# A change to a kernel

A Trainium2 kernel in raw Bass. Each change is traced through the code before it is run; then its result is given, and at the end why.

## The inputs

From the reference program:

~~~python
D_MODEL = 1024
BATCH = 1
SEQ = 1024
DEPTH = 1
DEC_BATCH = 8
DEC_SEQ = 1
PAST_LEN = 8192
PAGE_SIZE = 128
MLA_HEADS = 8
MLA_NOPE = 64
MLA_ROPE = 32
MLA_VDIM = 64
Q_LORA = 384
KV_LORA = 256
HG_HEADS = 4
HG_DK = 128
HG_DV = 128
HG_CHUNK = 32
MLA_WIDTH = MLA_HEADS * MLA_VDIM
HG_QK = HG_HEADS * HG_DK
HG_WIDTH = HG_HEADS * HG_DV
MIX_WIDTH = MLA_WIDTH + HG_WIDTH
OFF_CKV = Q_LORA
OFF_KR = OFF_CKV + KV_LORA
OFF_HG = OFF_KR + MLA_ROPE
IN_COLS = OFF_HG + 2 * HG_QK + 2 * HG_WIDTH
MEM_TOKENS = 256
MEM_HEADS = 4
MEM_HDIM = 128
D_FF = 2816
CONV_W = 3
Q_BLOCK = 128
ROPE_BASE = 10000.0
EPS = 1e-6
kernel_name = 'hybrid_mla_hgrn2_decode_step'
~~~

The reference program's inputs, by name, type and shape:

~~~text
x_prompt: float32 [1, 1024, 1024]
x_sample: float32 [8, 1, 1024]
mem_prompt: float32 [1, 256, 1024]
cache_ckv: float32 [1, 640, 128, 256]
cache_krope: float32 [1, 640, 128, 32]
page_table: int32 [8, 64]
cache_mem_k: float32 [1, 8, 256, 4, 128]
cache_mem_v: float32 [1, 8, 256, 4, 128]
state_hgrn: float32 [1, 8, 4, 128, 128]
state_conv: float32 [1, 8, 2, 2816]
norm_mix: float32 [1, 1024]
w_in: float32 [1, 1024, 2720]
norm_q: float32 [1, 384]
norm_kv: float32 [1, 256]
w_uq: float32 [1, 384, 8, 96]
w_uk: float32 [1, 256, 8, 64]
w_uv: float32 [1, 256, 8, 64]
hg_lb_raw: float32 [2, 512]
norm_hg: float32 [1, 128]
w_out: float32 [1, 1024, 1024]
norm_memx: float32 [1, 1024]
norm_mem: float32 [1, 1024]
w_mq: float32 [1, 1024, 4, 128]
w_mk: float32 [1, 1024, 4, 128]
w_mv: float32 [1, 1024, 4, 128]
w_mo: float32 [1, 4, 128, 1024]
norm_ffn: float32 [1, 1024]
w_up: float32 [1, 1024, 5632]
conv_w: float32 [1, 3, 2816]
conv_b: float32 [1, 2816]
w_down: float32 [1, 2816, 1024]
norm_final: float32 [1024]
~~~

## The kernel

This version passes the check below. Parts that the changes do not touch are left out, as marked.

~~~python
from contextlib import ExitStack
import numpy as np
import concourse.bass as bass
from concourse import mybir
ALU = mybir.AluOpType
ACT = mybir.ActivationFunctionType
AX = mybir.AxisListType.X
F32 = mybir.dt.float32
F32R = mybir.dt.float32r
I32 = mybir.dt.int32
U32 = mybir.dt.uint32
P = 128
# ... lines 13 to 15 left out
NT = T // P
# ... lines 17 to 22 left out
H = 8
# ... lines 24 to 54 left out
def build_program(nc, i, o):
    ctx = ExitStack()
    with ctx:
# ... lines 58 to 132 left out
        QK4, = place(A0, A1, ("QK4", [P, H // 2, 4, TT], F32))
# ... lines 134 to 138 left out
        ckl1 = at("ckl1", [P, TT], F32R, A0 + (2 * H - 1) * TT * 4)
# ... lines 140 to 146 left out
        rc1, rk1, KRT0, KPT0, KPT1, qlatR, qlat, qr = place(
            XT0, W0, *page(1), ("KRT0", [P, 512], F32), *[(f"KPT{n}", [P, 1024], F32) for n in (0, 1)],
            ("qlatR", [P, 2 * KV * 2, NS, H], F32), ("qlat", [P, KV, NS, H], F32), ("qr", [P, NS, H], F32))
# ... lines 150 to 158 left out
        wukT = at("wukT", [P, H, KVL], F32, XT0 + (GP * (KVL + ROPE) + 512) * 4)
# ... lines 160 to 164 left out
        nMx, snew, wnew, expd = dsm[0:NS, 104:136], dsm[0:NS, 136:144], dsm[0:NS, 168:200], dsm[0:NS, 200:328]
# ... lines 166 to 236 left out
        trig_in, wuv_in, ckv_out, kr_out = sem("trig_in"), sem("wuv_in"), sem("ckv_out"), sem("kr_out")
# ... lines 238 to 241 left out
        def use(key, banks, by):
            before = [last_of[b] for b in banks if b in last_of]
            stream = "r" if by[0] == "r" else "d"
            nth[stream] += 1
            nth[by] += 1
            uses[key] = (nth[stream], banks, by, nth[by], before, stream)
            for b in banks:
                last_of[b] = (by, nth[by])
# ... lines 250 to 260 left out
        def emptied(eng, key):
            eng.wait_ge(freed[uses[key][2]], uses[key][3])
# ... lines 263 to 267 left out
        def scores_of(n):
            q, b = units[n][0], uses[("S", n)][1][0]
# ... lines 270 to 292 left out
        for p2 in range(H // 2):
            job(("un", p2), KQ, [(64 * n, cols(w_uq, h * QK, h * QK + NOPE)) for n, h in enumerate((2 * p2, 2 * p2 + 1))])
# ... lines 295 to 298 left out
        for p2 in range(H // 2):
            job(("uk", p2), KV, [(0, cols(w_uk, p2 * P, p2 * P + P))])
# ... lines 301 to 321 left out
            f0, f1 = FPARTS[n][0], FPARTS[n][-1] + 1
            job(("down", n, c), f1 - f0, [(0, cols(w_down[f0 * P:f1 * P], c * P, c * P + P))])
        for kind, what in ffn_order():
            if kind == "up":
                for m, name in enumerate(("a", "b")):
                    job((name, what), KD, [(0, cols(w_up, m * FF + what * P, m * FF + what * P + P))])
                    if what in (NF - 3, NF - 2):
                        down_job(last, 2 * (what - NF + 3) + m)
            elif what[0] < last or what[1] >= 4:
                down_job(*what)
        def in_last(name):
            return name[0] == "down" and name[1] == last
        ring_jobs = [j for j in range(len(jobs)) if not in_last(jobs[j][0])]
        ring_place = {j: n for n, j in enumerate(ring_jobs)}
        def wtile(ring, at_, k):
            return ring[at_ % 2][:, 0:k * P].rearrange("p (k m) -> p k m", k=k)
        def weights(j):
            name, k = jobs[j][0], jobs[j][1]
            if in_last(name):
                c = name[2]
                if c < 4:
                    return lasth[c][:, :, :], lastl[c][:, :, :]
                home, part = (ring_place[job_no[("a", NF - 1)]] + (c - 4) // 2) % 2, slice(512 * (c % 2), 512 * (c % 2) + 512)
                return tuple(ring[home][:, part].rearrange("p (k m) -> p k m", k=4) for ring in (whi, wlo))
            return wtile(whi, ring_place[j], k), wtile(wlo, ring_place[j], k)
        hi_before, ss_before, a_, b_ = {}, {}, 0, 0
        for name, n in (("mix", KD), ("q", KQ), ("memx", KD), ("mem", KD), ("ffn", KD), ("final", KD)):
            hi_before[name], ss_before[name] = a_, b_
            a_, b_ = a_ + n, b_ + (1 if name == "mix" else n - 1)
        X_ACT = (0, 2, 4, 6, 7, 8)
        for n in range(NT + 1):
            if n == 4:
                use("cst", [2], "v")
            for half in range(2):
                use(("x", n, half), [(2 * n + half) % 8], "s" if half == 0 and n in X_ACT else "v")
        use("scv", [2], "v")
        use("idx", [0], "v")
        rec_bank = [0]
        def use_rec(key, by):
            rec_bank[0] ^= 1
            use(key, [6 + rec_bank[0]], by)
        def plan_recurrence(h):
            use_rec(("tk", h, 0), "rs"), use_rec(("tk", h, 1), "rs")
            use_rec(("a", h, 0), "rv")
            use_rec(("tv", h, 0), "rs"), use_rec(("tv", h, 1), "rs")
            use_rec(("a", h, 1), "rv")
            for half in range(2):
                for c in range(4):
                    use_rec(("u", h, half, c), "rs")
            use_rec(("ts", h), "rv")
            use_rec(("o", h, 0), "rv")
            use_rec(("ot", h, 0), "rv")
            use_rec(("sk", h, 0), "rv"), use_rec(("sk", h, 1), "rv")
            use_rec(("so", h, 0), "rv"), use_rec(("so", h, 1), "rv")
            use_rec(("o", h, 1), "rv")
            use_rec(("ot", h, 1), "rv")
            use_rec(("sot", h), "rv")
        for h in range(HG):
            for name in ("f", "g", "q", "i"):
                use_dense((name, h))
                if (name, h) == ("f", 0):
                    use_stat("stat_mix")
            plan_recurrence(h)
        for name in (("cq", 0), ("cq", 1), ("cq", 2), ("ckv", 0)):
            use_dense(name)
        use_stat("stat_q")
        use_dense(("ckv", 1))
        use_dense("kr")
        use_dense(("un", 0), "s")
        use("stat_kv", [6, 7], "s")
        use_dense(("un", 1), "s")
        use(("stat_kv", "samples"), [6], "s")
        for p2 in range(2, H // 2):
            use_dense(("un", p2), "s")
        for g in range(2):
            use_dense(("ur", g)), use_dense(("us", g))
        for p2 in range(H // 2):
            use_dense(("uk", p2), "s")
        rows_out = [("ckvo", 0), ("ckvo", 2), ("ckvo", 4), ("ckvo", 6), "kro", "ckvs", "krs"]
        for n in range(NT):
# ... lines 402 to 411 stand in the diff
        value_bank = {n: 6 + k % 2 for k, n in enumerate(value_units)}
        def value_unit(n):
            return n if n in value_bank else n + 1
        def turn_bank(n, half):
            return 4 + (n % 2 if units[n][0] < 2 else half)
        def plan_s(n):
            use(("S", n), [2 * (n % 2)] if units[n][0] < 2 else [2 * (n % 2), 2 * (n % 2) + 1], "es")
        plan_s(0), plan_s(1)
        for n, (q, heads) in enumerate(units):
            if n + 2 < len(units):
                plan_s(n + 2)
            for half in range(1 if q < 2 else 2):
                use(("pt", n, half), [turn_bank(n, half)], "sv"[half])
            if n - 1 in value_bank:
# ... lines 426 to 440 stand in the diff
        def turned(n):
            return PTr[buffer_of(n)]
        def plan_parts(g):
            use(("pp", g, 0), [0, 1], "s")
            use(("pp", g, 1), [2, 3], "s")
        plan_parts(0)
        use(("ps", 0), [4], "s")
        for g in range(GT):
            use(("gpt", g), [7], "s")
            if g + 1 < GT:
                plan_parts(g + 1)
            else:
                use("m1", [4], "v")
                use("m2", [0], "v")
            use(("go", g), [6], "s")
            if g + 1 < GT:
                use(("ps", g + 1), [4 + (g + 1) % 2], "s")
        use("fin", [6, 7], "v")
        use("lt", [6], "v")
        use("oT", [7], "v")
        for c in range(KD):
            use_dense(("out", c))
        for h in range(MH):
            if h in (1, 2):
                for half in range(2):
                    use(("mx", h - 1, half), [6 + half], "sv"[half])
            use_dense(("mq", h))
            if h == 0:
                use_stat("stat_memx")
        use("stat_mem", [6], "s")
        for n, name in enumerate(("mk", "mv")):
            for h in range(MH):
                use((name, h), [(4 * n + h) % 6], "v")
        for m in range(2):
            use(("mko", m), [6 + m], "s")
        for m in range(2):
            use(("mvt", m), [m], "s")
        use("qs", [2], "v")
        munits = [(q, hp) for q in range(NT) for hp in range(MH // 2)]
        def plan_ms(n):
            use(("ms", n), [n % 2], "ms")
        plan_ms(0), plan_ms(1)
        for n in range(len(munits)):
            if n + 2 < len(munits):
                plan_ms(n + 2)
            use(("mpt", n), [2 + n % 2], "s")
            if n:
                use(("mpo", n - 1), [4 + (n - 1) % 2], "v")
            if n == 12:
                use("sct", [6], "s")
            elif n == 13:
                use("spt", [7], "v")
            elif n == 14:
                use("spv", [6, 7], "v")
        use(("mpo", len(munits) - 1), [4 + (len(munits) - 1) % 2], "v")
        use("spo", [0], "v")
        sample_at = {4 + b: b for b in range(NS)}
        for c in range(KD):
            use_dense(("mo", c))
        for kind, what in ffn_order():
            if kind == "up":
                use_dense(("a", what))
                if what == 0:
                    use_stat("stat_ffn")
                use_dense(("b", what))
            elif what[0] < last:
                use_dense(("down", *what))
        end_banks, end_uses = [*uses[("a", NF - 1)][1], 6, 7, *uses[("b", NF - 1)][1]], [0]
        def use_end(key, by):
            use(key, [end_banks[end_uses[0] % 8]], by)
            end_uses[0] += 1
        def plan_y(n):
            use_end(("y", n, 0), "s"), use_end(("y", n, 1), "v")
        for c in range(KD):
            use_end(("end", 0, c), "v")
        for f in range(0, NF, 4):
            use_end(("tail", f), "s")
        for cc in (1, 2):
            for c in range(KD):
                use_end(("end", cc, c), "v")
# ... lines 521 to 562 left out
        def _(sp):
# ... lines 564 to 574 left out
            for j in range(2, len(jobs)):
                load_weight(sp, j)
                if j == job_no[("out", 1)]:
                    sp.dma_start(wuv[:, :, :], cols(w_uv, 0, H * VD)).then_inc(wuv_in, 16)
# ... lines 579 to 590 left out
                if j == job_no[("uk", H // 2 - 1)]:
                    sp.wait_ge(rstd_new, 3)
                    sp.dma_start(wuk[:, :, :], cols(w_uk, 0, H * NOPE)).then_inc(wuk_in, 16)
# ... lines 594 to 616 left out
                if j == job_no[("us", 1)]:
                    sp.wait_ge(rstd_new, 3)
                    sp.dma_start(wuv[:, :, :], cols(w_uv, 0, H * VD)).then_inc(wuv_in, 16)
# ... lines 620 to 627 left out
            for sm, n in ((sb_out, HG), (hst_out, HG), (ckv_out, 2), (kr_out, 2), (mk_out, 1), (mv_out, 1), (tail_out, 2), (cs_out, 1)):
# ... lines 629 to 639 left out
        def _(gp):
# ... lines 641 to 659 left out
            def load_pages(g):
                if g == 0:
                    emptied(gp, "idx")
                    gp.wait_ge(xt_out, 16)
                    gp.wait_ge(w_split, job_no[("uk", H // 2 - 1)] + 1)
                    full(gp, ("uk", H // 2 - 1))
                elif 2 <= g < SLOTS - 1:
                    full(gp, ("S", pair_end[g - 2]))
                elif g == SLOTS - 1:
                    full(gp, ("po", len(units) - 1))
# ... lines 670 to 695 left out
        def _(pe):
# ... lines 697 to 835 left out
                elif slot == 14:
                    hg_out(h, 0)
                elif slot == 19:
                    hg_turn_out(h, 0)
                elif slot == 20:
                    hg_sample_update(h)
                elif slot == 23:
                    hg_sample_out(h)
                elif slot == 26:
                    hg_out(h, 1)
                elif slot == 30:
                    hg_turn_out(h, 1)
                elif slot == 31:
                    hg_sample_turn_out(h)
            for h in range(HG):
                for n, name in enumerate(("f", "g", "q", "i")):
                    dense((name, h), XH, XL, mix_ready, then=lambda t: recurrence(h - 1, 8 * n + t) if h
                          else sample_sums("mix") if (name, t) == ("g", 0) else None)
                    if (name, h) == ("f", 0):
                        prompt_sums("mix")
            for n, name in enumerate((("cq", 0), ("cq", 1), ("cq", 2), ("ckv", 0))):
                dense(name, XH, XL, mix_ready, then=lambda t: recurrence(HG - 1, 8 * n + t))
            dense(("ckv", 1), XH, XL, mix_ready, then=lambda t: prompt_sums("q") if t == 2 else sample_sums("q") if t == 4 else None)
            dense("kr", XH, XL, mix_ready)
            def q_ready(t):
                pe.wait_ge(lo_done, hi_before["q"] + t + 1)
            for p2 in range(H // 2):
                dense(("un", p2), cqh, cql, q_ready, then=lambda t: prompt_sums("kv") if (p2, t) == (1, 0) else sample_sums("kv") if (p2, t) == (2, 0) else None)
            for g in range(2):
                dense(("ur", g), cqh, cql, q_ready)
                dense(("us", g), cqh, cql, q_ready)
            for p2 in range(H // 2):
                dense(("uk", p2), ckh, ckl, lambda t: pe.wait_ge(kv_lo, t + 1))
            pe.wait_ge(wuv_in, 16)
            for n in range(NT):
                key = ("v", n)
                begin(key)
                for c in range(KV):
                    ins = pe.matmul(bank(key), ckvT[:, c, n * P:n * P + P], wuv[:, c, :], start=(c == 0), stop=(c == KV - 1))
                end(ins)
                if n < 4:
                    turn(("ckvo", 2 * n), [ckvT[:, c, m * P:m * P + P] for m in (2 * n, 2 * n + 1) for c in range(KV)])
                elif n == 4:
                    begin("kro")
                    for m in range(NT):
                        ins = pe.transpose(bank("kro")[:, m * ROPE:m * ROPE + ROPE], trig[96:P, m * P:m * P + P], ident[96:P, 96:P])
                    end(ins)
                elif n == 5:
                    turn("ckvs", [ckvT[:, c, T:TT] for c in range(KV)])
                elif n == 6:
                    begin("krs")
                    end(pe.transpose(bank("krs")[0:NS, 0:ROPE], trig[96:P, T:TT], ident[96:P, 96:P]))
            def attention_scores(n):
                q, heads = units[n]
                key = ("S", n)
                begin(key)
                w = (q + 1) * P
                for hh, h in enumerate(heads):
                    for c0 in range(0, w, 512):
                        c1 = min(w, c0 + 512)
                        if len(heads) == 1:
                            out = bank(key, c0 // 512)[:, 0:c1 - c0]
                        else:
                            out = scores_of(n)[:, hh, 0:w]
                        ins = pe.matmul(out, q_of(h)[0:QK, q * P:q * P + P], k_of(h)[0:QK, c0:c1], start=True, stop=True)
                end(ins)
            def turn_probabilities(n):
                q, heads = units[n]
                pe.wait_ge(p_new, n + 1)
                if len(heads) == 1:
                    for half in range(2):
                        turn(("pt", n, half), [Pr[n % 2][:, m * P:m * P + P] for m in range(4 * half, min(q + 1, 4 * half + 4))])
                else:
                    tiles = [[Pr[n % 2][:, 512 * hh + m * P:512 * hh + m * P + P] for m in range(q + 1)] for hh in range(2)]
                    if q < 2:
                        turn(("pt", n, 0), tiles[0] + tiles[1])
                    else:
                        for hh in range(2):
                            turn(("pt", n, hh), tiles[hh])
            def pair_values(n):
# ... lines 916 to 923 stand in the diff
                    for hh, h in enumerate(heads):
                        r = 64 * hh
                        ins = pe.matmul(PS[r:r + 64, uses[key][1][0], 0:P], V[:, m, h * VD:h * VD + VD], turned(n)[:, 4 * hh + m, :],
                                        start=(m == 0), stop=(m == q), skip_group_check=True)
                end(ins)
            def attention_values(n):
                q, (h,) = units[n]
                key = ("po", n)
                begin(key)
                for m in range(q + 1):
                    for hh in range(2):
                        if m % 4 == 0:
                            emptied(pe, ("pt", n + hh - 1, m // 4))
                        r, c = 64 * hh, (h - 1 + hh) * VD
                        ins = pe.matmul(PS[r:r + 64, uses[key][1][0], 0:P], V[:, m, c:c + VD], turned(n + hh - 1)[:, m, :],
# ... lines 939 to 944 stand in the diff
                    attention_values(n)
            def latent_queries(n):
                if n == 2:
                    pe.wait_ge(wuk_in, 16)
                    pe.wait_ge(xt_out, 16)
                if 2 <= n < 4:
                    for m in (2 * n - 4, 2 * n - 3):
                        turn(("wk", m), [wuk[:, c, (2 * m + hh) * NOPE:(2 * m + hh + 1) * NOPE] for hh in range(2) for c in range(KV)])
                elif n == 4:
                    begin("qlat")
                    for m in range(4):
                        emptied(pe, ("wk", m))
                    for c in range(KV):
                        for h in range(H):
                            ins = pe.matmul(bank("qlat")[:, c * 64 + h * NS:c * 64 + h * NS + NS], wukT[0:NOPE, h, c * P:c * P + P],
                                            small[0:NOPE, 24 + h * NS:24 + h * NS + NS], start=True, stop=True)
                    end(ins)
                elif n == 5:
                    begin("snew")
                    emptied(pe, "qlat")
                    for c in range(KV):
                        pe.matmul(bank("snew")[0:NS, 0:64], small[:, 8 * c:8 * c + 8], qlat[:, c, :, :].rearrange("p b h -> p (b h)"),
                                  start=(c == 0), stop=False, skip_group_check=True)
                    end(pe.matmul(bank("snew")[0:NS, 0:64], krs0, qr[0:ROPE, :, :], start=False, stop=True, skip_group_check=True))
                    turn("ckvn", [small[:, 8 * c:8 * c + 8] for c in range(KV)])
            emptied(pe, ("uk", H // 2 - 1))
            pe.wait_ge(krk_new, 1)
            pe.wait_ge(q_new, 2)
            attention_scores(0)
            attention_scores(1)
            for n in range(len(units)):
                if n + 2 < len(units):
                    attention_scores(n + 2)
                turn_probabilities(n)
                if n - 1 in value_bank:
                    unit_values(n - 1)
                latent_queries(n)
            unit_values(len(units) - 1)
            def part_scores(g):
                begin(("pp", g, 0)), begin(("pp", g, 1))
                b, kr = g // NG, KRT[g % 2][:, :]
                pe.wait_ge(kr_turned, g + 1)
                for r in range(4):
                    q4 = slice(32 * r, 32 * r + 32)
                    pe.matmul(PS[0:H, r, :], qr[q4, b, :], kr[q4, :], start=True, stop=False, skip_group_check=True,
                              tile_position=(32 * r, 0))
                def slice_of(s):
                    n, l = (s - 1) // 2, (s - 1) % 2
                    return qlatR[:, 2 * n + l, b, :], KPT[(4 * g + n) % KSLOTS][:, l * 512:l * 512 + 512]
                for s in range(1, 8):
                    q, kp = slice_of(s)
                    j = 32 * (s % 4)
                    if s % 2:
                        pe.wait_ge(kp_turned, 5 * g + (s + 1) // 2)
                    for r in range(4):
                        q4 = slice(32 * r, 32 * r + 32)
                        ins = pe.matmul(PS[j:j + H, r, :], q[q4, :], kp[q4, :], start=(s < 4), stop=(s in (6, 7)), skip_group_check=True,
                                        tile_position=(32 * r, j))
                if g:
                    turn_weights(g - 1)
                pe.wait_ge(kp_turned, 5 * g + 5)
                q, kp = slice_of(8)
                for r in range(4):
                    q4 = slice(32 * r, 32 * r + 32)
                    for c in range(2):
                        ins = pe.matmul(PS[32 * c:32 * c + H, r, 256 * c:256 * c + 256], q[q4, :], kp[q4, 256 * c:256 * c + 256],
                                        start=False, stop=True, skip_group_check=True, tile_position=(32 * r, 32 * c))
                    if r % 2:
                        end(ins)
            def sum_scores(g):
                key = ("ps", g)
                begin(key)
                for half in range(2):
                    emptied(pe, ("pp", g, half))
                    for j in range(4):
                        ins = pe.matmul(PS[32 * j:32 * j + 32, uses[key][1][0], 256 * half:256 * half + 256].rearrange("p (r c) -> p r c", r=2), sel32[:, :],
                                        pieces[:, 2 * half:2 * half + 2, j * P:j * P + P], start=(half == 0), stop=(half == 1), skip_group_check=True)
                end(ins)
            def turn_weights(g):
                emptied(pe, ("ps", g))
# ... lines 1025 to 1084 left out
            for p2 in range(H // 2):
                for c in range(KV):
                    ins = pe.matmul(bank("oT")[:, p2 * 16:p2 * 16 + 16], wuv[:, c, p2 * P:p2 * P + P], lat[:, c, :, 2 * p2:2 * p2 + 2],
# ... lines 1088 to 1234 left out
        def _(act):
# ... lines 1236 to 1410 left out
            def nope_out(p2):
                key = ("un", p2)
                full(act, key)
                act.activation(by3(q_of(2 * p2)[0:NOPE, :]), chunks(key, 0, 64), ACT.Copy, scale=SCALE)
                act.activation(by3(q_of(2 * p2 + 1)[0:NOPE, :]), chunks(key, 64, P), ACT.Copy, scale=SCALE).then_inc(freed["s"], 1)
# ... lines 1416 to 1419 left out
            def keys_out(p2):
                key = ("uk", p2)
                full(act, key)
                act.activation(by3(k_of(2 * p2)[0:NOPE, :]), chunks(key, 0, 64), ACT.Copy)
                act.activation(by3(k_of(2 * p2 + 1)[0:NOPE, :]), chunks(key, 64, P), ACT.Copy).then_inc(freed["s"], 1)
            nope_out(0)
            rstd_columns("kv", RB2[:, :], KVL, lambda: nope_out(1))
            for p2 in range(2, H // 2):
                nope_out(p2)
# ... lines 1429 to 1436 left out
            rope_keys(range(4, H)).then_inc(krk_new, 1)
# ... lines 1438 to 1442 left out
            act.dma_start(o["krope_prompt"][0, 0].rearrange("(n p) r -> p n r", p=P), kro[:, 0:NT, :]).then_inc(kr_out, 16)
            act.dma_start(o["krope_sample"][0, :, 0], kro[0:NS, NT, :]).then_inc(kr_out, 16)
            emptied(act, "ckvs")
            act.dma_start(o["ckv_prompt"][0, 0].rearrange("(n p) l -> p n l", p=P), ckvo[:, :, :]).then_inc(ckv_out, 16)
            act.dma_start(o["ckv_sample"][0, :, 0], ckvos[:, :]).then_inc(ckv_out, 16)
            def exp_scores(n):
                q, heads = units[n]
                w = (q + 1) * P
                act.wait_ge(p_max, n + 1)
                if n >= 2:
                    full(act, ("pt", n - 2, 0 if units[n - 2][0] < 2 else 1))
# ... lines 1454 to 1467 left out
            def values_out(n):
                q, heads = units[n]
# ... lines 1470 to 1474 left out
            for n, (q, heads) in enumerate(units):
                key = ("pt", n, 0)
                m = min(q + 1, 4)
                if n == 1:
                    act.wait_ge(kr_out, 32)
                    act.wait_ge(ckv_out, 32)
# ... lines 1481 to 1488 left out
                if n + 2 < len(units):
# ... lines 1490 to 1492 left out
                if n in (2, 3):
                    act.wait_ge(xt_out, 16)
                    m = 2 * n - 4
                    copy_out(("wk", m), wukT[0:NOPE, 2 * m:2 * m + 2, :].rearrange("p h l -> p (h l)"), bank(("wk", m))[0:NOPE, :])
            values_out(len(units) - 1)
# ... lines 1498 to 1519 left out
            for g in range(GT):
# ... lines 1521 to 1528 left out
                else:
                    cat_high(0), cat_high(1)
                    act.wait_ge(c_new, 1)
                    act.activation(wnew[:, 0:H], wnew[:, 0:H], ACT.Exp).then_inc(c_exp, 1)
# ... lines 1533 to 1653 left out
        def _(ve):
# ... lines 1655 to 1923 left out
            for k in range(KQ):
                ve.tensor_tensor(cqr[:, k, :], cqr[:, k, :], RB2[:, :], ALU.mult).then_inc(cq_new, 1)
            scaled(("ckv", 1), ckvT[:, 1, :], RB1[:, :])
            ve.wait_ge(cq_new, KQ)
            for k in range(KQ):
                ve.wait_ge(hi_done, base + k + 1)
                ve.scalar_tensor_tensor(out=cql[:, k, :], in0=cqr[:, k, :], scalar=gains[:, 40 + k:41 + k], in1=cqh[:, k, :],
                                        op0=ALU.mult, op1=ALU.subtract).then_inc(lo_done, 1)
            ve.wait_ge(kv_sq, 2)
            ve.tensor_tensor(SS[:, :], SS[:, :], SQ[:, :], ALU.add).then_inc(kv_sum, 1)
            full(ve, "kr")
            ve.wait_ge(trig_in, 16)
            ve.tensor_tensor(by3(trig[96:P, :]), chunks("kr", 64, 96), by3(trig[0:32, :]), ALU.mult)
            ve.wait_ge(lo_done, hi_before["q"] + KQ)
            take_now(ve.tensor_tensor(by3(cqr[96:P, 2, :]), chunks("kr", 96, P), by3(trig[32:64, :]), ALU.mult))
            step(ve.tensor_tensor(trig[96:P, :], trig[96:P, :], cqr[96:P, 2, :], ALU.add))
            ve.tensor_tensor(trig[96:P, :], trig[96:P, :], RB1[96:P, :], ALU.mult).then_inc(krT_new, 1)
            refine("stat_kv", RB2)
            for c in range(KV):
                ve.scalar_tensor_tensor(out=ckvT[:, c, :], in0=ckvT[:, c, :], scalar=gains[:, 43 + c:44 + c], in1=RB2[:, :],
                                        op0=ALU.mult, op1=ALU.mult).then_inc(kv_new, 1)
            for c in range(KV):
                ve.wait_ge(kv_hi, c + 1)
                ve.tensor_tensor(ckl[c][:, :], ckvT[:, c, :], ckh[:, c, :], ALU.subtract).then_inc(kv_lo, 1)
            ve.wait_ge(trig4_in, 8 * 16)
            ve.wait_ge(krT_new, 1)
            for g in range(2):
                for name, trigs, out in (("ur", cos4, ropeA), ("us", sin4, ropeB)):
                    full(ve, (name, g))
                    take_now(ve.scalar_tensor_tensor(out=by3(out[:, :]), in0=chunks((name, g)), scalar=SCALE, in1=by3(trigs[:, :]),
                                                     op0=ALU.mult, op1=ALU.mult))
                for n in range(4):
                    r = slice(32 * n, 32 * n + 32)
                    ins = ve.tensor_tensor(q_of(4 * g + n)[64:96, :], ropeA[r, :], ropeB[r, :], ALU.add)
                ins.then_inc(q_new, 1)
                ve.wait_ge(q_new, g + 1)
            emptied(ve, ("un", H // 2 - 1))
            ve.tensor_copy(small[:, 0:16].rearrange("p (c b) -> p c b", c=KV), ckvT[:, :, T:TT])
            ve.tensor_copy(small[96:P, 16:24], trig[96:P, T:TT])
            step(ve.tensor_copy(small[0:QK, 24:88].rearrange("p (a c b) -> p a c b", a=H // 2, c=2), QK4[0:QK, :, 0:2, T:TT]))
            for n in range(NT):
                full(ve, ("v", n))
                take(ve.tensor_copy(V[:, n, :], bank(("v", n))))
                if n < 4:
                    key = ("ckvo", 2 * n)
                    full(ve, key)
                    take(ve.tensor_copy(ckvo[:, 2 * n:2 * n + 2, :].rearrange("p n l -> p (n l)"), bank(key)))
                elif n == 5:
                    full(ve, "ckvs")
                    take(ve.tensor_copy(ckvos[:, :], bank("ckvs")[0:NS, 0:KVL]))
            def softmax_max(n):
                q, heads = units[n]
                w = (q + 1) * P
                key = ("S", n)
                full(ve, key)
                if len(heads) == 1:
                    b0 = uses[key][1][0]
                    diagonal = PS[:, b0 + q // 4, (q % 4) * P:(q % 4 + 1) * P]
                    step(ve.tensor_tensor(diagonal, diagonal, causal[:, :], ALU.add))
                    ve.tensor_reduce(small[:, 96 + 2 * (n % 4):97 + 2 * (n % 4)], PS[:, b0:b0 + 2, :].rearrange("p b k -> p (b k)")[:, 0:w], AX, ALU.max,
                                     negate=True).then_inc(p_max, 1)
                else:
                    diagonal, c = scores_of(n)[:, :, q * P:w], 96 + 2 * (n % 4)
                    step(ve.tensor_tensor(diagonal, diagonal, bc(causal[:, :], 1, 2), ALU.add))
                    ve.tensor_reduce(small[:, c:c + 2], scores_of(n), AX, ALU.max, negate=True).then_inc(p_max, 1)
            def softmax_scale(n):
                q, heads = units[n]
                w = (q + 1) * P
                emptied(ve, ("S", n))
                c = 2 * (n % 4)
                if len(heads) == 1:
                    step(ve.reciprocal(small[:, 112 + c:113 + c], small[:, 104 + c:105 + c]))
                    ins = ve.tensor_scalar(Pr[n % 2][:, 0:w], Pr[n % 2][:, 0:w], small[:, 112 + c:113 + c], None, ALU.mult)
                else:
                    step(ve.reciprocal(small[:, 112 + c:114 + c], small[:, 104 + c:106 + c]))
                    for hh in range(2):
                        row = Pr[n % 2][:, 512 * hh:512 * hh + w]
                        ins = ve.tensor_scalar(row, row, small[:, 112 + c + hh:113 + c + hh], None, ALU.mult)
                ins.then_inc(p_new, 1)
            softmax_max(0)
# ... lines 2004 to 2009 stand in the diff
                    softmax_scale(n + 1)
                if q >= 2:
                    key = ("pt", n, 1)
                    full(ve, key)
                    if values_before(n) is not None:
                        full(ve, ("po", values_before(n)))
                    m = q + 1 if len(heads) == 2 else q - 3
                    take(ve.tensor_copy(turned(n)[:, 4:4 + m, :].rearrange("p m q -> p (m q)"), bank(key)[:, 0:m * P]))
                if n in (2, 3):
                    m = 2 * n - 3
                    full(ve, ("wk", m))
                    take(ve.tensor_copy(wukT[0:NOPE, 2 * m:2 * m + 2, :].rearrange("p h l -> p (h l)"), bank(("wk", m))[0:NOPE, :]))
                if n == 3:
                    ve.wait_ge(ckv_out, 32)
                    for r in range(4):
                        ve.tensor_copy(qr[32 * r:32 * r + 32, :, :], small[64:96, 24:88].rearrange("p (h b) -> p b h", h=H))
                    ve.tensor_copy(krs0, small[96:P, 16:24])
                elif n == 4:
                    full(ve, "qlat")
                    take_now(ve.tensor_copy(qlat[:, :, :, :], bank("qlat")[:, 0:P].rearrange("p (c h b) -> p c b h", c=KV, h=H)))
                elif 6 <= n < 10:
                    r = n - 6
                    for a in range(4):
                        ve.tensor_copy(qlatR[32 * r:32 * r + 32, a::4, :, :], qlat[32 * a:32 * a + 32, :, :, :])
                elif n == 5:
                    full(ve, "snew")
                    take_now(ve.tensor_tensor(sprod, bank("snew")[0:NS, 0:64].rearrange("p (b h) -> p b h", b=NS), bc(ident[0:NS, 0:NS], 2, H), ALU.mult))
                    step(ve.tensor_reduce(snew, sprod.rearrange("p b h -> p h b"), AX, ALU.add))
                    full(ve, "ckvn")
                    take(ve.tensor_copy(ckvN[:, 0:KVL], bank("ckvn")[0:NS, 0:KVL]))
                    ve.memset(ckvN[:, KVL:KVL + 1], 1.0)
                    ve.memset(wnew, 0.0)
            def turn_rope_keys(g):
                ve.wait_ge(page_in[g % SLOTS], 32 * (g // SLOTS + 1))
                if g >= 2:
                    full(ve, ("pp", g - 2, 1))
                ve.transpose(KRT[g % 2][:, :], rk[g % SLOTS][:, :, :].rearrange("p t r -> p (t r)")).then_inc(kr_turned, 1)
            def turn_key_pair(g, n):
                before = 4 * g + n - KSLOTS
                if before >= 0:
                    full(ve, ("pp", before // 4, 1))
                if n == 3:
                    turn_last_slice(g, 0)
                    return
                ve.transpose(KPT[(4 * g + n) % KSLOTS][:, :].rearrange("p (l t c) -> p l t c", l=2, t=GP),
                             rc[g % SLOTS][:, :, 64 * n:64 * n + 64].rearrange("p t (l c) -> p l t c", l=2)).then_inc(kp_turned, 1)
            def turn_last_slice(g, l):
                ve.transpose(KPT[(4 * g + 3) % KSLOTS][:, 512 * l:512 * l + 512].rearrange("p (t c) -> p t c", t=GP),
                             rc[g % SLOTS][:, :, 192 + 32 * l:224 + 32 * l]).then_inc(kp_turned, 1)
            def group_max(g):
                full(ve, ("ps", g))
                ve.tensor_reduce(nmax[:, g:g + 1], bank(("ps", g)), AX, ALU.max, negate=True).then_inc(g_max, 1)
                if g % NG == NG - 1:
                    b = g // NG
                    ve.wait_ge(g_max, g + 1)
                    ve.tensor_reduce(nmS[:, b:b + 1], nmax[:, NG * b:NG * b + NG], AX, ALU.min).then_inc(seq_w, 1)
            def sequence_total(b):
                ve.wait_ge(seq_wd, b + 1)
                step(ve.tensor_tensor(lprod, lsum[:, NG * b:NG * b + NG], wgt, ALU.mult))
                ve.tensor_reduce(Oacc[:, b, KVL:KVL + 1], lprod, AX, ALU.add).then_inc(seq_l, 1)
            emptied(ve, ("S", len(units) - 1))
            ve.memset(PS[:, 0:4, :], 0.0).then_inc(part_zero, 1)
            turn_rope_keys(0)
            for n in range(3):
                turn_key_pair(0, n)
            full(ve, ("po", len(units) - 1))
            ve.tensor_reduce(sel32[:, :], ident[:, :].rearrange("p (j h) -> p h j", j=4), AX, ALU.add)
            turn_key_pair(0, 3)
            turn_last_slice(0, 1)
            step(ve.memset(Oacc[:, NS - 1, 0:KVL], 0.0))
            for g in range(GT):
                if g + 1 < GT:
                    turn_rope_keys(g + 1)
                    for n in range(4):
                        turn_key_pair(g + 1, n)
                group_max(g)
                if g + 1 < GT:
                    turn_last_slice(g + 1, 1)
            full(ve, "m1")
            step(ve.tensor_reduce(nMx, bank("m1")[0:NS, 0:P].rearrange("p (j h) -> p h j", j=4), AX, ALU.min))
            take_now(ve.scalar_tensor_tensor(out=nMx[:, 0:H], in0=snew, scalar=-1.0, in1=nMx[:, 0:H], op0=ALU.mult, op1=ALU.min))
            ve.tensor_copy(expd.rearrange("p (j h) -> p j h", j=4), bc(nMx, 1, 4)).then_inc(c_diff, 1)
            ve.tensor_tensor(wnew[:, 0:H], snew, nMx[:, 0:H], ALU.add).then_inc(c_new, 1)
# ... lines 2093 to 2118 left out
            for c in range(KV):
                ins = ve.tensor_copy(lat[:, c, :, :].rearrange("p (k j) h -> p k j h", k=2),
                                     bank("lt").rearrange("p (k c j h) -> p c k j h", k=2, c=KV, j=4)[:, c, :, :, 0:H])
# ... lines 2122 to 2309 left out
~~~

## The check

Each version is built for the chip and then run in the instruction-level simulator with its race detector on. The run must end, and the outputs must be finite and agree with the reference within bounds. A version can fail by a data race, a semaphore race, a deadlock, NaN or inf, wrong values, a read of memory that it has not written, or a refusal by the build. The simulator fills memory that was never written with NaN and refuses most reads of bytes that still belong to an earlier tile.

## Change 1, to the kernel above

~~~diff
--- before.py
+++ after.py
@@ -402,10 +402,9 @@
             use(("v", n), [6 if n % 2 == 0 else 3 * (dense_set[0] ^ 1)], "v")
             if n < len(rows_out):
                 use(rows_out[n], [7], "s" if rows_out[n] in ("kro", "krs") else "v")
-        units = [(q, (2 * p2, 2 * p2 + 1)) for q in range(2) for p2 in range(H // 2)]
-        FIRST, pair_end = len(units), []
+        units, pair_end = [], []
         for p2 in range(H // 2):
-            for q in (4, 2, 5, 3, 6, 7):
+            for q in (4, 0, 5, 1, 6, 2, 7, 3):
                 units += [(q, (2 * p2, 2 * p2 + 1))] if q < 4 else [(q, (2 * p2,)), (q, (2 * p2 + 1,))]
             pair_end.append(len(units) - 1)
         value_units = [n for n, (q, heads) in enumerate(units) if heads[-1] % 2]
@@ -426,15 +425,15 @@
                 use(("po", n - 1), [value_bank[n - 1]], "s")
             if 2 <= n < 4:
                 for m in (2 * n - 4, 2 * n - 3):
-                    use(("wk", m), [1 + 2 * (m % 2)], "sv"[m % 2])
+                    use(("wk", m), [7 - m % 2], "sv"[m % 2])
             elif n == 4:
-                use("qlat", [1], "v")
+                use("qlat", [6], "v")
             elif n == 5:
-                use("snew", [3], "v")
-                use("ckvn", [1], "v")
+                use("snew", [7], "v")
+                use("ckvn", [6], "v")
         use(("po", len(units) - 1), [value_bank[len(units) - 1]], "s")
         def buffer_of(n):
-            return n % 2 if n < FIRST else n % 4
+            return n % 2 if n < 4 else n % 4
         def values_before(n):
             before = [m for m in range(n) if buffer_of(m) == buffer_of(n)]
             return value_unit(before[-1]) if before else None
@@ -916,8 +915,6 @@
                 q, heads = units[n]
                 key = ("po", n)
                 begin(key)
-                if n == 0:
-                    emptied(pe, ("v", NT - 1))
                 for hh in range(1 if q < 2 else 2):
                     emptied(pe, ("pt", n, hh))
                 for m in range(q + 1):
@@ -939,6 +936,8 @@
                                         start=(m == 0), stop=(m == q), skip_group_check=True)
                 end(ins)
             def unit_values(n):
+                if n == value_units[0]:
+                    emptied(pe, ("v", NT - 1))
                 if len(units[n][1]) == 2:
                     pair_values(n)
                 else:
@@ -2004,6 +2003,9 @@
             softmax_max(1)
             softmax_scale(0)
             for n, (q, heads) in enumerate(units):
+                if n == 1:
+                    ve.wait_ge(kr_out, 32)
+                    ve.wait_ge(ckv_out, 32)
                 if n + 2 < len(units):
                     softmax_max(n + 2)
                 if n + 1 < len(units):
~~~

### Trace

1. The diff, hunk by hunk.
 - `units`: the eight q<2 pairs no longer lead. Each head pair runs q = 4,0,5,1,6,2,7,3, twelve units.
 - Plan: wk moves to banks 7/6, qlat to 6, snew to 7, ckvn to 6. `buffer_of` switches at 4 instead of 8.
 - `pair_values`: loses `emptied(pe, ("v", NT - 1))`.
 - `unit_values`: gains that wait at `value_units[0]`.
 - VectorE loop: gains waits `kr_out` 32 and `ckv_out` 32 at n = 1.

2. Unit table. The old count is 8 + 4·10 = 48; the new count is 4·12 = 48. Unit 0 = (4,h0), 1 = (4,h1), 2 = (0,pair), 3,4 = q5, 5 = (1,pair), 6,7 = q6, 8 = (2,pair), 9,10 = q7, 11 = (3,pair). Value units are 1,2,4,5,7,8,10,11,..., 32 in all, so po banks alternate 6,7: po1=6, po2=7, po4=6, po5=7, and po47=7. `pair_end` = 11,23,35,47. Each is the last score unit of its heads, so the page loads waiting on `full(gp, ("S", pair_end[g - 2]))` still follow every read of those q and k rows.

3. Score banks. S(0) now takes banks 0,1 and S(1) takes 2,3, both free of wk, qlat, snew and ckvn. That is why those four moved: with q = 4 first, banks 1 and 3 hold scores. `use` collects `before` from all listed banks, so a last v in bank 0 or 3 is included. VectorE drains all eight v tiles before `softmax_max(0)`, so the wait can be met.

4. Do banks 6 and 7 close a cycle? PE and plan order agree: S(n+2), pt(n), po(n-1), latent(n).
 - n=2: po1 in 6, wk0 in 7, wk1 in 6. wk1 needs po1 emptied by ScalarE. ScalarE's exp_scores(4) needs `p_max` 5, from softmax_max(4), which precedes the wk1 copy on VectorE.
 - n=3: po2 in 7, wk2 in 7, wk3 in 6. wk2 needs po2 drained, wk3 needs VectorE's wk1 copy from n=2. Plan order puts po before wk on "s"; the line with `values_out` is left out, but that plan order is unchanged.
 - n=4: qlat in 6 after wk3.
 - n=5: po4 in 6 after VectorE takes qlat at n=4; snew in 7 after wk2; ckvn in 6 after po4 is drained.
 - n=6: po5 in 7 after snew.
 Every awaited event lies behind instructions that can proceed, so no cycle appears.

5. Do counts on `freed["v"]` match? The plan lists pt(n,1), then the odd wk, qlat or snew/ckvn. VectorE executes pt(n,1) under `q >= 2`, then those takes. At n=2 and n=5 there is no half 1 in either plan or code. Counts agree.

6. Turn banks. pt2 (q=0, n even) uses bank 4 on "s". pt5 (q=1, n odd) uses bank 5 on "s", behind pt(4,1) on "v"; pt(6,1) then follows pt5 on bank 5. Mixed owners are stored as `(by, nth[by])`, so the right semaphore is named.

7. Probability buffers. Units 0..11 take 0,1,0,1,0,1,2,3,0,1,2,3. `values_before`: n=2 waits po1, n=3 po1, n=4 po2, n=5 po4, n=8 po4, n=9 po5, n=10 po7, n=11 po7; n=12 waits po8. Singles (3,4) sit in 1,0, (6,7) in 2,3 and (9,10) in 1,2, always distinct. po1 is issued at PE n=2 after turn(2), so the copy of pt2 waiting for it does not block it. `exp_scores(n)` picks half 0 or 1 by q of n-2, matching the unit that last used that Pr.

8. Slots read against slots written. A q=4 unit: ScalarE writes slots 0–3, VectorE slot 4 (`m = q - 3 = 1`), and PE reads 0–4 with waits at m=0 and m=4. q=7 gives 4+4. Pair q=3: VectorE copies 4 tiles to slots 4–7. The ScalarE copy body for pairs is left out but depends on q alone as far as shown.

9. New early VectorE writes. At n=0 it writes slot 4 of buffer 0, at n=1 slot 4 of buffer 1; formerly its first such write was at n=8. Could an outgoing DMA still read those bytes? ScalarE's own guard before n=1 is `kr_out` 32 and `ckv_out` 32, and VectorE now has both. They are met, since ScalarE issues those DMAs before its loop, after `emptied(act, "ckvs")`. The Trainium skill's DMA page says only the full 16 per DMA means all data landed; 32 for two DMAs is the full count.

10. Buffer 0 at n=0 has no such wait. The old n=0 unit (q=0 pair) already filled slots 0 and 4 of buffer 0 there, because PE reads `4 * hh + m`. The new unit fills 0–4, and the 4 KiB between cannot contain the 8 KiB `ckvo`. Likewise Pr[1] was formerly written at columns 0:128 and 512:640, and now at 0:640. The addresses are left out, so a small tensor in the gap cannot be excluded.

11. Buffers 2 and 3 are first written at n=6 and 7 instead of 10 and 11. By then `full` of pt6 implies PE finished wk, qlat and snew. VectorE may still be copying qlat to qlatR at n=6..9, but those are placed between XT0 and W0; where PTr lies is left out.

12. Moved v wait: `value_units[0]` = 1, the first V reader, is unit_values(1), which goes to attention_values. Left inside `pair_values` at n==0 it would never run; it now guards the first read.

13. Tail. VectorE starts KRT and KPT 0–2 after S(47) is emptied, before `full(ve, ("po", 47))`. Formerly only buffers 2,3 were still being read there; now po46 may still read buffers 1 and 2, and po47 buffer 3. KPT0 and KPT1 lie between XT0 and W0. KPT2's address is left out, so a clash with buffer 1 is possible but not shown.

14. Weighing. No printed line gives a cycle, miscount or unguarded reuse. The riskiest access is VectorE's first copies into the probability buffers, closed by the added `ve.wait_ge(ckv_out, 32)` for buffer 1. What remains rests on unseen overlays (buffers 2,3 at n=6, KPT2 at the tail), which would show as a data race. The forecast is a pass.

Verdict before the run: it passes the check (chance of passing: 70 in 100).

### Result

The version passed the check. It also gave the right result on a Trainium2 chip.

## Why change 1 passed

A near version failed with a data race:

~~~text
RaceCondition: Single-core race (core 0)
WRITE(PT1_122) without proper synchronization with prior op READ(ckvos_124) that updates ckv_out to 32, but this WRITE only waited on ckv_out >= 0. The prior op is SDMA packets on HWDGE queue of Activation (qActDynamicHW) engines 0,1,2,3,4,5,6,7 (#25 on engine 0).
Prior Instruction I-16909 : ACT DMACopy out=[dt.float32@out_ckv_sample_dram_set:[[256, 8], [1, 256]]] in=[dt.float32@ckvos_124_set:[[256, 8], [1, 256]]] queue=qActDynamicHW mode=Copy oob_is_err=True cce_op=AluOpType.bypass single_packet=False ant_dge_precooked=True  update:S[ckv_out]+=16
[cut]
~~~

From that version to this one:

~~~diff
--- before.py
+++ after.py
@@ -2004,4 +2004,7 @@
             softmax_scale(0)
             for n, (q, heads) in enumerate(units):
+                if n == 1:
+                    ve.wait_ge(kr_out, 32)
+                    ve.wait_ge(ckv_out, 32)
                 if n + 2 < len(units):
                     softmax_max(n + 2)
~~~

The weakest place is VectorE's copy at n = 1. With `(4, 0, 5, 1, 6, 2, 7, 3)`, unit 1 is (4, head 1). The branch `if q >= 2` therefore runs at once and writes `turned(n)[:, 4:4 + m, :]` with m = 1, slot 4 of buffer 1.

In the kernel before the change the first eight units have q < 2. VectorE's first such copy comes at n = 8, after its own `ve.wait_ge(ckv_out, 32)` at n = 3.

The near version lacks only the two waits at `n == 1`. Its message reports a write to `PT1_122` that only waited on `ckv_out >= 0`, so it is not ordered after the ACT-queue DMA that reads `ckvos_124` and updates `ckv_out` to 32. The part of the message shown does not name the writer, but adding waits to VectorE alone removed the race, which points to that VectorE copy. ScalarE's own n = 1 waits do not order it: PE's turn of ("pt", 1, 1) does not depend on ScalarE having passed them.

The deciding rule is in the code and the message: here the overlaid bytes need a wait on the writing engine, VectorE, for the outgoing ACT-queue DMA, or another engine's wait that a dependency carries over to it. The DMA skill page adds that only the full 16 per DMA means all data landed, so two DMAs need 32.

The moved `emptied(pe, ("v", NT - 1))` also runs, because `value_units[0]` is 1. A version without that move was not run.

The trace in hindsight. The forecast was right. Step 9 decided it, naming VectorE's early write to slot 4 of buffer 1 and the added waits.

Step 9's "issues those DMAs before its loop, after `emptied(act, "ckvs")`" is false for two of the four: the `kr_out` DMAs stand above that line.

Step 10's "the 4 KiB between" is false: between slots 0 and 4 lie three slots, 3 × 128 × 4 = 1536 bytes. The 8 KiB `ckvo` still does not fit.

Steps 10, 11 and 13 rest on left-out addresses, and step 4's ScalarE order and step 8's pair copy on left-out lines. The pass settles their doubts for the simulator: no race was reported on buffer 0, `Pr[1]`, buffers 2 and 3, or `KPT2`.

To carry over. When reordering work makes an engine's first write to an overlaid buffer come earlier, check that this engine itself still waits, before that write, for the DMA reading the old bytes; another engine's wait covers it only if a dependency carries it over.
